# A change to a kernel

A Trainium2 kernel in Tile. Each change is traced through the code before it is run; then its result is given, and at the end why.

## The inputs

From the reference program:

~~~python
D_MODEL = 1024
BATCH = 1
SEQ = 1024
DEPTH = 1
DN_HEADS = 8
DN_HEAD_DIM = 128
DN_W = DN_HEADS * DN_HEAD_DIM
DN_CONV = 4
DN_CHUNK = 64
NSA_HEADS = 16
NSA_GROUPS = 4
NSA_REP = NSA_HEADS // NSA_GROUPS
NSA_HEAD_DIM = 64
NSA_W = NSA_HEADS * NSA_HEAD_DIM
NSA_KV_W = NSA_GROUPS * NSA_HEAD_DIM
CMP_LEN = 32
CMP_STRIDE = 16
CMP_HIDDEN = 2 * NSA_HEAD_DIM
SLC_LEN = 64
SLC_TOPK = 8
WINDOW = 256
ATT_QBLK = 128
SLC_QBLK = 64
D_FF = 4 * D_MODEL
IN_WIDTH = 4 * DN_W + 2 * DN_HEADS + NSA_W + 6 * NSA_KV_W + 3 * NSA_HEADS + 2 * D_MODEL
EPS = 1e-6
NEG = -1e30
FORCE = 1e9
kernel_name = "hybrid_gdn_nsa_parallel_block"
_drawn_inputs = setup_inputs
def setup_inputs(seed: int = 0) -> dict:
    key = jax.random.key(seed)
    ks = jax.random.split(key, 24)
    f32 = jnp.float32
    L = DEPTH
    def nrm(k, shape, scale):
        return jax.random.normal(k, shape, f32) * scale
    def gain(k, n):
        return 1.0 + 0.02 * jax.random.normal(k, (L, n), f32)
    dt = jnp.exp(jax.random.uniform(ks[4], (L, DN_HEADS), f32, math.log(1e-3), math.log(1e-1)))
    flat = CMP_LEN * NSA_HEAD_DIM
    return {
        "x": nrm(ks[0], (BATCH, SEQ, D_MODEL), 1.0),
        "norm_mix": gain(ks[1], D_MODEL),
        "w_in": nrm(ks[2], (L, D_MODEL, IN_WIDTH), D_MODEL ** -0.5),
        "dn_conv": nrm(ks[3], (L, DN_CONV, 3 * DN_W), DN_CONV ** -0.5),
        "dn_a_log": jnp.log(jax.random.uniform(ks[5], (L, DN_HEADS), f32, 1.0, 16.0)),
        "dn_dt_bias": dt + jnp.log(-jnp.expm1(-dt)),
        "dn_out_norm": gain(ks[6], DN_HEAD_DIM),
        "nsa_q_norm": gain(ks[7], NSA_HEAD_DIM),
        "nsa_k_norm_cmp": gain(ks[8], NSA_HEAD_DIM),
        "nsa_k_norm_slc": gain(ks[9], NSA_HEAD_DIM),
        "nsa_k_norm_win": gain(ks[10], NSA_HEAD_DIM),
        "cmp_pos_k": nrm(ks[11], (L, CMP_LEN, NSA_HEAD_DIM), 0.1),
        "cmp_w1_k": nrm(ks[12], (L, flat, CMP_HIDDEN), flat ** -0.5),
        "cmp_w2_k": nrm(ks[13], (L, CMP_HIDDEN, NSA_HEAD_DIM), CMP_HIDDEN ** -0.5),
        "cmp_pos_v": nrm(ks[14], (L, CMP_LEN, NSA_HEAD_DIM), 0.1),
        "cmp_w1_v": nrm(ks[15], (L, flat, CMP_HIDDEN), flat ** -0.5),
        "cmp_w2_v": nrm(ks[16], (L, CMP_HIDDEN, NSA_HEAD_DIM), CMP_HIDDEN ** -0.5),
        "w_proj_dn": nrm(ks[17], (L, DN_W, D_MODEL), DN_W ** -0.5),
        "w_proj_nsa": nrm(ks[18], (L, NSA_W, D_MODEL), NSA_W ** -0.5),
        "w_out": nrm(ks[19], (L, D_MODEL, D_MODEL), D_MODEL ** -0.5),
        "norm_mlp": gain(ks[20], D_MODEL),
        "w_up": nrm(ks[21], (L, D_MODEL, D_FF), D_MODEL ** -0.5),
        "w_down": nrm(ks[22], (L, D_FF, D_MODEL), D_FF ** -0.5),
    }
def setup_inputs(seed=0):
    import zlib
    import numpy as np
    out = dict(_drawn_inputs(seed))
    spreads = {}
    factors = {'norm_mix': 4.202,
     'dn_out_norm': 8.0,
     'nsa_q_norm': 8.0,
     'nsa_k_norm_cmp': 107.304,
     'nsa_k_norm_slc': 24.492,
     'nsa_k_norm_win': 25.612,
     'cmp_pos_k': 8.0,
     'cmp_pos_v': 26.704,
     'norm_mlp': 12.792}
    for name, (base, spread) in spreads.items():
        noise = np.random.default_rng([zlib.crc32(name.encode()), seed]).standard_normal(out[name].shape)
        drawn = base * np.exp(spread * noise) if base else spread * noise
        out[name] = __import__('jax').numpy.asarray(drawn.astype(out[name].dtype))
    for name, factor in factors.items():
        out[name] = (out[name] * factor).astype(out[name].dtype)
    return out
~~~

## The kernel

This version passes the check below. Parts that the changes do not touch are left out, as marked.

~~~python
from contextlib import ExitStack
from types import SimpleNamespace
import numpy as np
import concourse.bass as bass
import concourse.tile as tile
from concourse import mybir
from concourse._compat import with_exitstack
F32 = mybir.dt.float32
F32R = mybir.dt.float32r
BF16 = mybir.dt.bfloat16
AF = mybir.ActivationFunctionType
OP = mybir.AluOpType
AX = mybir.AxisListType
PSUM = bass.MemoryType.PSUM
DRAM = bass.MemoryType.DRAM
S = 1024
D = 1024
NT = 8
NDN = 8
NG = 4
NCMP = 63
DFF = 4096
EPS = 1e-6
BIG = 1e35
FLT_MIN = 1.17549435e-38
ASTR = 128 * 128 + 128
# ... lines 27 to 33 stand in the diff
    f = np.float32
    p = np.arange(128)[:, None]
    c = np.arange(128)[None, :]
    same = (p // CH) == (c // CH)
    ident = (p == c).astype(f)
    tri = (same & (p <= c)).astype(f)
    blk = same.astype(f)
    i, j = p % CH, np.arange(CH)[None, :]
    m1 = np.where(j < i, 0, 1e30).astype(f)
    m2 = np.where(i <= j, 0, -1e30).astype(f)
    l1 = ((i // 32 == j // 32) & (i // 16 != j // 16)).astype(f)
    l2 = (i // 32 != j // 32).astype(f) + 0 * m1
    d = p + 896 - np.arange(1024)[None, :]
    msel = np.where(d >= 0, 0, BIG).astype(f)
    d = p + 256 - np.arange(384)[None, :]
    mwin = np.where((d >= 0) & (d < 256), 0, BIG).astype(f)
# ... lines 50 to 58 stand in the diff
    hot = ((((p >= 80) & (p < 92)) | ((p >= 96) & (p < 112))) & (p % 4 == r)).astype(f)
    anyv = (pos[:, :, 0] >= 31).astype(f)
    j = np.arange(16)[None, None, :]
    bt = pos // 64
    forced = (j == 0) | (j == bt)
    okm = ((j <= bt) & ~forced).astype(f).reshape(128, 128)
    addm = np.where(forced, 1e9, np.where(j <= bt, 0.0, -1e30)).astype(f).reshape(128, 128)
    def far(pos):
        v = np.stack([-f(slope(h)) * (pos - 512).astype(f) for h in range(16)]).reshape(4, 4, -1)
        out = []
        for _ in range(3):
            hi = (v.view(np.uint32) & np.uint32(0xFFFFF000)).view(f)
            out.append(hi)
            v = v - hi
        return np.concatenate(out, 1)
    kx = np.zeros((4, 2, 64, 1024), f)
    kx[:, 0, 0:16] = np.where(np.arange(1024)[None] // 64 == np.arange(16)[:, None], 1e30, 0)
    kx[:, :, 16:28] = far(np.arange(1024))[:, None]
    kx[:, 0, 49:64:2] = kx[:, 0, 1:16:2]
    kx[:, 1, 48:64] = kx[:, 0, 0:16]
    for br in range(2):
        for hl in range(2):
            kx[:, br, 32 + 8 * hl + 4 * br:36 + 8 * hl + 4 * br] = -1.0
    kcc = np.zeros((4, 32, 256), f)
# ... lines 83 to 89 stand in the diff
        for k in names:
            at[k] = (i, o, parts[k].shape[1])
            o += parts[k].shape[1]
        packs.append(np.ascontiguousarray(np.concatenate([parts[k] for k in names], axis=1)))
    return packs, at, kx, kcc
def prep(I):
    f = np.float32
    I = {k: np.asarray(v, dtype=f) for k, v in I.items()}
    con = np.ascontiguousarray
    def units(w, n):
        k, c = w.shape
# ... lines 101 to 103 left out
    gt = w[:, 6720:8768]
    sm = np.concatenate([w[:, 4096:4112], w[:, 6672:6720]], 1)
    nb = np.concatenate([w[:, 5648:5904], w[:, 6160:6416], w[:, 5904:6160], w[:, 6416:6672], w[:, 4112:5136]], 1)
    nb = nb.reshape(4, 2, 128, 8, 256).transpose(3, 0, 2, 1, 4)
    pn = I["w_proj_nsa"][0].reshape(4, 2, 2, 64, 1024).transpose(0, 2, 1, 3, 4).reshape(1024, 1024)
    conv = I["dn_conv"][0].T.reshape(24, 128, 4).transpose(1, 0, 2).reshape(128, 96)
    twice = [np.concatenate([I[n][0], I[n][0]])[:, None] for n in ("nsa_q_norm", "nsa_k_norm_slc", "nsa_k_norm_win")]
    cst, _, kx, kcc = constants()
    cols = np.concatenate([I["norm_mix"][0].reshape(8, 128).T, I["norm_mlp"][0].reshape(8, 128).T,
                           I["dn_out_norm"][0][:, None]] + twice + [conv], 1)
    rows = np.concatenate([I["dn_a_log"][0], I["dn_dt_bias"][0], I["nsa_k_norm_cmp"][0]])[None]
    cw1, cpos = [], []
    for n in ("k", "v"):
        cw1.append(I["cmp_w1_" + n][0].reshape(4, 4, 128, 128).transpose(0, 2, 1, 3))
        cpos.append(I["cmp_pos_" + n][0].reshape(16, 128).T)
# ... lines 119 to 121 left out
    return dict(
        x=con(I["x"][0].T.reshape(8, 128, 1024)), w_dn=units(dn, 32), w_gt=units(gt, 16), w_sm=units(sm, 1)[0], w_cp=units(w[:, 5136:5648], 4), w_nb=con(nb),
        w_pd=units(I["w_proj_dn"][0], 8), w_pn=units(pn, 8), w_o=units(I["w_out"][0], 8), w_u=units(I["w_up"][0], 32),
        w_d=con(wd), cols=con(cols), rows=con(rows), cw1=con(cw1), cpos=con(cpos), cw2=con(cw2),
        cst0=cst[0], cst1=cst[1], cst2=cst[2], kx=kx, kcc=kcc)
@with_exitstack
def body(ctx: ExitStack, tc: tile.TileContext, A, out):
    nc = tc.nc
    V, SC, GP, PE, SY = nc.vector, nc.scalar, nc.gpsimd, nc.tensor, nc.sync
    _, AT, _, _ = constants()
    PL, stacks = SimpleNamespace(), {}
    def pool(n, bufs=1, side="left", **kw):
        stacks[n] = ExitStack()
        setattr(PL, n, stacks[n].enter_context(tc.tile_pool(name=n, bufs=bufs, side=side, **kw)))
    def bank(n, bufs):
        pool(n, bufs, space=PSUM)
    def shut(*names):
        for n in names:
            stacks.pop(n).close()
    cp = ctx.enter_context(tc.tile_pool(name="consts", bufs=1))
    wp = ctx.enter_context(tc.tile_pool(name="wp", bufs=1))
    pool("cq")
    dr = ctx.enter_context(tc.tile_pool(name="scratch", bufs=1, space=DRAM))
    def f(ap):
        return ap.bitcast(F32) if ap.dtype == F32R else ap
    def act(o, i, fn=AF.Copy, **kw):
        return SC.activation(o, i, fn, **kw)
    def mm(o, l, r, start, stop):
        return PE.matmul(o, l, r, start=start, stop=stop, skip_group_check=True)
    def dup(ap, n):
        p = ap.shape[0]
        return ap.rearrange("p (n d) -> p n d", n=n).unsqueeze(2).to_broadcast([p, n, 2, 64])
    def split(src, hi, lo):
        act(hi, src)
        V.tensor_tensor(lo, src, f(hi), OP.subtract)
    def gemm(ps, ks):
        n = len(ks)
        for i, (lh, ll, rh, rl) in enumerate(ks):
            mm(ps, lh, rh, i == 0, False)
            mm(ps, lh, rl, False, False)
            mm(ps, ll, rh, False, i == n - 1)
# ... lines 163 to 171 stand in the diff
    bank("ga", 1)
    bank("gb", 1)
    for n in "tsc":
        bank("p" + n, 2)
    ctx.enter_context(tc.tile_pool(name="pad", bufs=1, side="right")).tile([128, 8], F32, name="pad")
    pool("hp", side="right")
    pool("pb", side="right")
    pool("pa")
    xs = []
    sm_raw = PL.pa.tile([128, 8, 64], F32, name="smr")
    SY.dma_start(sm_raw, A["w_sm"])
    cols = cp.tile([128, A["cols"].shape[1]], F32, name="cols")
    SY.dma_start(cols, A["cols"])
    for half in range(2):
        for k in range(8):
            xs.append(PL.pa.tile([128, 512], F32, name=f"x{half}{k}"))
            SY.dma_start(xs[-1], A["x"][k, :, half * 512:(half + 1) * 512])
        if half == 0:
            load_consts(cp, 0)
            cp_raw = [wp.tile([128, 4, 128], F32, name="wr", bufs=3) for _ in range(2)]
            for i in range(2):
                SY.dma_start(cp_raw[i], A["w_cp"][0][:, 4 * i:4 * i + 4])
    ident = K("ident")
    rows = cp.tile([128, A["rows"].shape[1]], F32, name="rows")
    SY.dma_start(rows, A["rows"][0].partition_broadcast(128))
    mhalf = cp.tile([128, 64], F32, name="mhalf")
    GP.memset(mhalf, -0.5)
    def rsqrt(o, ss, scale, eps):
        n = ss.shape[1]
        V.tensor_scalar(o, ss, scale, eps, op0=OP.mult, op1=OP.add)
        GP.tensor_tensor(o, o, mhalf[:ss.shape[0], :n], OP.pow)
    def root_rows(sa, ps, tag, sb, r4, rd=None):
        p = ps.tile([128, 512], F32, name=tag)
        for i in range(4):
            mm(p[:, i:i + 1], sa[:, i * 128:(i + 1) * 128], K("ones")[:, 0:1], True, True)
# ... lines 207 to 209 left out
        V.tensor_tensor(d, ident.unsqueeze(1).to_broadcast([128, 4, 128]),
                        r4.unsqueeze(2).to_broadcast([128, 4, 128]), OP.mult)
        p = ps.tile([128, 512], F32, name=tag)
        mm(p, K("ones"), flat(d), True, True)
        return p
    gcd = dr.tile([8, 1024], F32, name="gcd")
    ond = dr.tile([8, 128, 1024], F32, name="ond")
# ... lines 217 to 223 left out
    asc = [dr.tile([NT, ASTR], F32, name=f"asc{i}") for i in range(2)]
    xzs = [dr.tile([2, NT, ASTR], F32, name=f"xzs{i}") for i in range(2)]
# ... lines 226 to 238 left out
    hh = PL.hp.tile([128, 8, S], F32R, name="hh")
    hl = PL.hp.tile([128, 8, S], F32R, name="hl")
    def proj(ps, ks, half):
        sl = slice(half * 512, (half + 1) * 512)
        gemm(ps, [(ks[k][0], ks[k][1], hh[:, k, sl], hl[:, k, sl]) for k in range(8)])
    HALF = [slice(0, 512), slice(512, 1024)]
    turn_g = [0]
    def gtile(w=512):
        turn_g[0] += 1
        if turn_g[0] % 2:
            return PL.gb.tile([128, w], F32, name="g") if hasattr(PL, "gb") else PL.pT.tile([128, w], F32, name="T")
        return PL.ga.tile([128, w], F32, name="g")
    def flat(ap):
        return ap.rearrange("p a b -> p (a b)")
    due = []
    def at(step, rank, fn, *args):
        due.append((step, rank, len(due), fn, args))
    sm = parts(sm_raw[:, 0:4], 64) + parts(sm_raw[:, 4:8], 64)
    rows_r = PL.hp.tile([128, 2, 512], F32, name="rr")
    col_r = PL.hp.tile([128, 64], F32, name="cr")[:, 0:8]
    def x_part(half, k):
        x = xs[8 * half + k]
        sl = HALF[half]
        act(hh[:, k, sl], x, AF.Copy, scale=cols[:, k:k + 1])
        V.scalar_tensor_tensor(hl[:, k, sl], x, cols[:, k:k + 1], f(hh[:, k, sl]), op0=OP.mult, op1=OP.subtract)
    def x_sums(half):
        sa = [PL.pa.tile([128, 512], F32, name=f"sa{i}") for i in range(2)]
        for k in range(8):
# ... lines 267 to 271 left out
            (GP if half or k >= 4 else V).tensor_tensor(sa[k // 4], sa[k // 4], sq, OP.add)
# ... lines 273 to 281 left out
    def cp_out(u, half, ps):
        x = CX["x", u]
        for q, o in ((slice(0, 64), 0), (slice(64, 128), S - 64)):
            dst = x[q, o:o + S].rearrange("p (l b) -> p b l", b=64)[:, 32 * half:32 * half + 32]
            V.tensor_tensor(dst, by_block(ps[q]), by_block(rows_r[q, half]), OP.mult)
        if half:
            SY.dma_start(x[64:128, 0:S - 64], x[0:64, 64:S])
            SY.dma_start(x[0:64, S:2 * S], x[64:128, S - 64:2 * S - 64])
    CX = {}
    exT = PL.pb.tile([64, S], F32, name="exT")
    CX["x", 0] = PL.pb.tile([128, 2 * S], F32, name="cx")
# ... lines 293 to 295 left out
    proj(p_sm, sm, 0)
# ... lines 297 to 300 left out
    proj(p_cp, CX["w", 0], 0)
    x_root(0, sa)
    small_out(0, p_sm)
    cp_out(0, 0, p_cp)
    sa = x_sums(1)
    p_sm, p_cp = [PL.pc.tile([128, 512], F32, name="c") for _ in range(2)]
    proj(p_sm[0:64], sm, 1)
    proj(p_cp, CX["w", 0], 1)
    x_root(1, sa)
# ... lines 310 to 316 stand in the diff
    ek = PL.cq.tile([128, 8, NT], F32, name="ek")
    beta = PL.cq.tile([128, 8, NT], F32, name="beta")
    hbeta = PL.cq.tile([128, 8, NT], F32, name="hbeta")
    beg = PL.cq.tile([128, 8, NT], F32, name="beg")
    def gating():
        pb = PL.pb
        ext = PL.pt.tile([128, NT, 64], F32, name="tp")
        for t in range(NT):
            PE.transpose(ext[:, t, :], exT[:, t * 128:(t + 1) * 128], ident[:64, :64])
        act(gates, ext[:, :, 16:64], AF.Tanh, scale=0.5)
# ... lines 327 to 343 stand in the diff
        V.tensor_scalar(hbeta, th, 0.25, 0.25, op0=OP.mult, op1=OP.add)
        xa = pb.tile([128, 8, NT], F32, name="xa")
        V.tensor_tensor(xa, ext[:, :, 8:16].rearrange("p t h -> p h t"),
                        rows[:, 8:16].unsqueeze(2).to_broadcast([128, 8, NT]), OP.add)
        e = pb.tile([128, 8, NT], F32, name="e")
        V.scalar_tensor_tensor(e, xa, -1.0, xa, op0=OP.mult, op1=OP.max)
        act(e, e, AF.Exp, scale=-1.0)
        na = pb.tile([128, 8], F32, name="na")
        act(na, rows[:, 0:8], AF.Exp)
        V.tensor_scalar(na, na, -1.0, None, op0=OP.mult)
        s1 = pb.tile([128, 8, NT], F32, name="s1")
        V.tensor_scalar(s1, e, 2.0, None, op0=OP.add)
        V.reciprocal(s1, s1)
        V.tensor_tensor(s1, s1, e, OP.mult)
        s2 = pb.tile([128, 8, NT], F32, name="th")
        V.tensor_tensor(s2, s1, s1, OP.mult)
        ln = pb.tile([128, 8, NT], F32, name="ln")
# ... lines 361 to 363 left out
        V.scalar_tensor_tensor(ln, ln, 1.0, s1, op0=OP.add, op1=OP.mult)
        V.tensor_scalar(ln, ln, 2.0, None, op0=OP.mult)
        V.scalar_tensor_tensor(ln, xa, 0.0, ln, op0=OP.max, op1=OP.add)
        V.tensor_tensor(ln, ln, na.unsqueeze(2).to_broadcast([128, 8, NT]), OP.mult)
        pg = PL.pc.tile([128, 64], F32, name="c")
        mm(pg, K("tri"), ln.rearrange("p h t -> p (h t)"), True, True)
        act(gc, pg.rearrange("p (h t) -> p h t", t=NT))
        pg = PL.pc.tile([128, 64], F32, name="c")
        mm(pg, K("blk"), ln.rearrange("p h t -> p (h t)"), True, True)
        V.tensor_tensor(ek, pg.rearrange("p (h t) -> p h t", t=NT), gc, OP.subtract)
        act(ek, ek, AF.Exp)
        act(eg, gc, AF.Exp)
        V.tensor_tensor(beg, beta, eg, OP.mult)
        pg = PL.pc.tile([64, 128], F32, name="c")
        PE.transpose(pg, gc.rearrange("p h t -> p (h t)"), ident)
        gct = pb.tile([64, 128], F32, name="gct")
        act(gct, pg)
        SY.dma_start(gcd.rearrange("h (t k) -> (h t) k", k=128), gct)
    kcb = PL.cq.tile([128, NG, 128], F32, name="kcb")
    vcb = PL.cq.tile([128, NG, 128], F32, name="vcb")
    def cp_prep(u):
        CX["w", u] = unit(A["w_cp"][u])
    def cp_rows(u, half):
        if half == 0:
            CX["x", u] = PL.pb.tile([128, 2 * S], F32, name="cx")
        ps = gtile()
        proj(ps, CX["w", u], half)
        cp_out(u, half, ps)
    def cmp_load(v):
        pos = PL.pb.tile([128, 16], F32, name="pos", bufs=2)
        SY.dma_start(pos, A["cpos"][v])
        CX["pos", v] = pos
        CX["w2", v] = PL.pb.tile([128, 64], F32, name="w2", bufs=2)
        SY.dma_start(CX["w2", v], A["cw2"][v])
    def cmp_hidden(u, i):
# ... lines 399 to 401 left out
        SY.dma_start(w1, A["cw1"][v, i])
        if i == 0:
            CX["h", u] = PL.ps.tile([128, 2, NCMP], F32, name="s")
        for j in range(4):
            l = 8 * i + 2 * j
            o = 64 * (l % 16) + l // 16
            mm(CX["h", u], w1[:, j, :], x.rearrange("p (g c) -> p g c", g=2)[:, :, o:o + NCMP],
               i == 0 and j == 0, i == 3 and j == 3)
        if u % 2 == 0:
            if i == 0:
                CX["pb", v] = PL.pb.tile([128, 4, 128], F32, name="pb")
            p = CX["pb", v]
            t_ = PL.pb.tile([128, 4, 128], F32, name="pt")
            V.tensor_tensor(t_ if i else p, w1,
                            CX["pos", v][:, 4 * i:4 * i + 4].unsqueeze(2).to_broadcast([128, 4, 128]), OP.mult)
            if i:
                V.tensor_tensor(p, p, t_, OP.add)
    def cmp_act(u):
        pb = PL.pb
        bp = PL.pc.tile([128, 1], F32, name="c")
        for j in range(4):
            mm(bp, CX["pb", u][:, j, :], K("ones")[:, 0:1], j == 0, j == 3)
        bias = pb.tile([128, 1], F32, name="bias", bufs=2)
        V.tensor_copy(bias, bp)
        a = pb.tile([128, 2, 2, NCMP], F32, name="ga", bufs=1)
        for i in range(2):
            act(a[:, i], CX["h", 2 * u + i], AF.Identity, bias=bias)
        b = pb.tile([128, 2, 2, NCMP], F32, name="gb", bufs=1)
# ... lines 430 to 433 left out
        act(b, b, AF.Tanh, scale=float(np.float32(np.sqrt(2 / np.pi))))
# ... lines 435 to 437 left out
    def cmp_out(u):
        pb = PL.pb
        pc = PL.pc.tile([128, 4, 64], F32, name="c")
        for o in (0, 64) if u else (0,):
            for g in range(NG):
                mm(pc[o:o + NCMP, g, :], CX["b", u][:, g // 2, g % 2, :], CX["w2", u], True, True)
        if u == 1:
            GP.memset(vcb, 0.0)
            for o in (0, 64):
                act(vcb[o:o + NCMP, :, o:o + 64], pc[o:o + NCMP], AF.Copy, scale=0.5)
            return
        kr = pb.tile([64, 4, 64], F32, name="ga")
        act(kr[:NCMP], pc[:NCMP], AF.Copy, scale=0.5)
        sq = pb.tile([64, 4, 64], F32, name="gb")
        V.tensor_tensor(sq[:NCMP], kr[:NCMP], kr[:NCMP], OP.mult)
        ss = pb.tile([64, 4], F32, name="kss")
        V.tensor_reduce(ss[:NCMP], sq[:NCMP], axis=AX.X, op=OP.add)
# ... lines 455 to 503 left out
    def t4(name, bufs, n=128):
        return pd.tile([128, 4, n], F32, name=name, bufs=bufs)
    def t2(name, bufs):
        return PL.p2.tile([128, 4, 128], F32, name=name, bufs=bufs)
# ... lines 508 to 510 left out
    Q2 = [slice(0, 64), slice(64, 128)]
# ... lines 512 to 547 left out
    def head(h, s0):
        H = {}
# ... lines 550 to 577 left out
        def k_natural(half):
            sl = S4[half]
# ... lines 580 to 588 left out
        def k_turn(half):
            sl = S4[half]
# ... lines 591 to 623 left out
        def blocks():
# ... lines 625 to 627 left out
            X = xi[:, 0]
# ... lines 629 to 708 left out
        def chunk(c):
# ... lines 710 to 722 left out
            if c < 15:
                p2 = PL.pc.tile([128, 128], F32, name="c")
                mm(p2, H["ke", half][:, i, :], vn, True, True)
                H["S"] = Sn = PL.p2.tile([128, 128], F32, name="St", bufs=2)
# ... lines 727 to 741 left out
        def out_turn(half):
# ... lines 743 to 748 left out
            SY.dma_start(odd[h, :, half * 512:(half + 1) * 512], flat(of))
        at(s0 - 2, 2, decay_rows)
        for i, s in enumerate((1, 0, 2, 3)):
# ... lines 752 to 777 left out
    def fill_rows(src, dst):
# ... lines 779 to 781 left out
        def go(half):
# ... lines 783 to 786 left out
            act(x, x, AF.Tanh, scale=0.5)
            SY.dma_start(dst[:, half * 512:(half + 1) * 512], x)
        return prep, [lambda s, i=i: at(s, 1, go, i) for i in range(2)]
    def fill_nb(u):
        w, X = [], {}
        def prep():
            for kp in range(4):
                wr = wp.tile([128, 2, 256], F32, name="wr", bufs=3)
                SY.dma_start(wr, A["w_nb"][u, kp])
# ... lines 796 to 798 left out
                w.append((wh, wl))
        def go(t):
            tk = slice(t * 128, (t + 1) * 128)
# ... lines 802 to 805 left out
            act(x, ps, AF.Copy, scale=col_r[:, t:t + 1])
# ... lines 807 to 809 left out
            sq = flat(t4("tmp", 1))[:, 0:256]
            act(sq, x, AF.Square)
            ss = PL.p2.tile([128, 4], F32, name="fss", bufs=2)
            V.tensor_reduce(ss, sq.rearrange("p (a b) -> p a b", a=4), axis=AX.X, op=OP.add)
            rsqrt(ss, ss, 1.0 / 64, EPS)
            x4 = x.rearrange("p (a b) -> p a b", a=4)
            V.tensor_tensor(x4, x4, ss.unsqueeze(2).to_broadcast([128, 4, 64]), OP.mult)
            X[t] = x
        def turn(t):
            tk = slice(t * 128, (t + 1) * 128)
            x = X.pop(t)
            pt = PL.pt.tile([128, 2, 128], F32, name="tp")
            for i in range(2):
                PE.transpose(pt[:, i, :], x[:, i * 128:(i + 1) * 128], ident)
            o = PL.p2.tile([128, 2, 128], F32, name="fo", bufs=2)
            if u < 2:
                act(o, pt, AF.Copy, scale=cols[:, 18 + u:19 + u])
            else:
                act(o, pt, AF.Copy, scale=qcol)
# ... lines 829 to 837 left out
    gts = [fill_rows(A["w_gt"][u], gtd[u]) for u in range(16)]
    s = 10
    for h in range(NDN):
        head(h, s)
        last = s
        s += 8
        fills = gts if h == 7 else nbs[6:] if h == 6 else [nbs[h], gts.pop(0)]
# ... lines 845 to 848 left out
                s += 1
    END, FULL = last + 24, last + 28
    def tail_b():
        shut("pb")
        pool("pf", side="right")
        pool("p2", side="right")
        for i in range(2):
            vns.append(PL.p2.tile([128, 128], F32, name=f"vn{i}", bufs=1))
            GP.memset(vns[i], 0.0)
# ... lines 858 to 864 stand in the diff
        shut("pf", "hp")
        pool("pr", side="right")
# ... lines 867 to 887 stand in the diff
        V.tensor_copy(far, raw)
        QC = [[pn.tile([128, 4, 128], F32R, name=f"qc{i}{j}") for j in range(4)] for i in range(2)]
        for t in range(8):
            a = QC[t // 4][t % 4]
            V.tensor_copy(a[64:96], hot[64:96])
            V.tensor_copy(a[96:128].rearrange("p r (h c) -> p r h c", h=2), K("edge")[96:128, 2 * t:2 * t + 2]
                          .unsqueeze(1).unsqueeze(3).to_broadcast([32, 4, 2, 64]))
        nsp = [pn.tile([128, 80], F32, name=f"nsp{i}") for i in range(2)]
        for a in nsp:
            GP.memset(a, 0.0)
# ... lines 898 to 909 stand in the diff
        ks, kd, _ = kk[g]
        sl = slice(c * 512, (c + 1) * 512)
        src = nsd[4 + g // 2:8:2, 64 * (g % 2):64 * (g % 2) + 64, sl].rearrange("b p t -> p b t")
        ra, rb = [PL.pn.tile([128, 2, 512], F32, name=n) for n in ("ra", "rb")]
        SY.dma_start(ra[0:64], src)
        SY.dma_start(ra[64:128], A["kx"][g, :, :, sl].rearrange("b p t -> p b t"))
        SY.dma_start(rb[0:64], src)
        SY.dma_start(rb[64:128], src)
        act(ks[:, :, sl], ra)
        act(kd[:, :, sl], rb)
# ... lines 920 to 926 stand in the diff
        src = nsd[8 + 2 * g:10 + 2 * g, :, t * 128:(t + 1) * 128].rearrange("a (r d) t -> d (a r) t", r=2)
        SY.dma_start(raw[0:64], src)
        SY.dma_start(raw[64:128], src)
        return raw
    def g2(ap):
        return ap.rearrange("p a b -> p (a b)")
    def at3(when, fn, *args):
        if when < 0:
# ... lines 935 to 940 stand in the diff
        gt = gates[:, t, 12 * g:12 * g + 12].rearrange("p (r c) -> p r c", c=3)
        spans = []
        for br in range(2):
            t0 = 0 if br == 0 else max(0, t - 2)
            spans.append((t0, t + 1 - t0))
        def load():
            if t == 0:
                keys(g)
            X["qr"] = queries(g, t)
            X["qn"] = qn = PL.pn.tile([128, 2, 128], F32, name="qn", bufs=2)
            SY.dma_start(qn, nsd[8 + 2 * g:10 + 2 * g, :, t * 128:(t + 1) * 128].rearrange("a p t -> p a t"))
        def parts():
            qr = X["qr"]
            X["qd"] = qd = PL.pn.tile([128, 4, 128], F32R, name="qd", bufs=5)
            act(qd, qr)
            act(qc()[0:64], qr[0:64])
            V.tensor_tensor(qd[64:128], qr[64:128], f(qd[64:128]), OP.subtract)
# ... lines 958 to 981 stand in the diff
                V.scalar_tensor_tensor(pp, pc, FLT_MIN, pc, op0=OP.is_ge, op1=OP.mult)
                V.tensor_tensor(pp, pp, rc.unsqueeze(2).to_broadcast([128, 4, 64]), OP.mult)
                V.scalar_tensor_tensor(pp, pp, FLT_MIN, pp, op0=OP.is_ge, op1=OP.mult)
                pr = PL.pn.tile([128, 16, 4], F32, name="pr", bufs=2)
                V.tensor_reduce(pr.rearrange("p a b -> p (a b)"), pp.rearrange("p r c -> p c r"), axis=AX.X, op=OP.add)
                im = PL.pn.tile([128, 16], F32, name="im", bufs=2)
                V.tensor_reduce(im, pr[:, :, 0:3], axis=AX.X, op=OP.add)
                V.scalar_tensor_tensor(im, pr[:, :, 3], 0.5, im, op0=OP.mult, op1=OP.add)
                V.scalar_tensor_tensor(im[:, 1:16], pr[:, 0:15, 3], 0.5, im[:, 1:16], op0=OP.mult, op1=OP.add)
                V.tensor_tensor(im, im, okm[:, t, :], OP.mult)
                V.tensor_tensor(im, im, addm[:, t, :], OP.add)
                m8 = PL.pn.tile([128, 8], F32, name="m8", bufs=2)
                V.max(m8, im)
                V.match_replace(im, m8, im, -3e38)
# ... lines 996 to 1010 stand in the diff
        def cmp_part():
            p = X["pT"]
            X["pT"] = pT = PL.pn.tile([128, 2, 128], F32, name="PT", bufs=2)
# ... lines 1014 to 1027 stand in the diff
            if "mx" not in X:
                X["mx"] = PL.pn.tile([128, 2, 4], F32, name="mx", bufs=2)
                if t >= 4:
                    X["mx2"] = PL.pn.tile([128, 4], F32, name="mx2", bufs=2)
            ps = PL.pS.tile([128, 512], F32, name="S")
            mm(ps[:, :w], qc()[0:96, r, :], kk[g][0][0:96, br, t0 * 128 + a:t0 * 128 + b], True, True)
            mask = msel[:, 128 * (7 - t):] if br == 0 else mwin[:, 128 * (3 - n):]
            junk = PL.pn.tile([128, 512], F32, name="junk", bufs=2)
            o = X["mx2"][:, r:r + 1] if a else X["mx"][:, br, r:r + 1]
            V.tensor_tensor_reduce(junk[:, :w], ps[:, :w], mask[:, a:b], 1.0, 3e38, OP.add, OP.min, o)
        def peaks():
            mx = X["mx"]
            if t >= 4:
                V.tensor_tensor(mx[:, 0], mx[:, 0], X["mx2"], OP.min)
            mt = mts[i % 2]
# ... lines 1043 to 1049 stand in the diff
            for r in range(4):
                act(qc()[96:112, r, :], p[96:112], AF.Copy, scale=hot[96:112, r, 0:1])
        def weights(br, k):
            ks, kd, vv = kk[g]
            kt = slice(k * 128, (k + 1) * 128)
            ps = PL.pT.tile([128, 4, 128], F32, name="T")
            mm(g2(ps), kd[:, br, kt], g2(X["qd"]), True, False)
# ... lines 1057 to 1101 stand in the diff
            at3(i - 1.5, keys_half, g, 1)
        at3(i - 3.2, parts)
        at3(i - 2.75, cmp_scores)
        at3(i - 2.5, cmp_choose)
        at3(i - 2.2, cmp_turn)
        at3(i - 2.1, cmp_part)
        at3(i - 1.95, cmp_values)
        at3(i - 1.85, cmp_out)
        if t >= 4:
            at3(i - 1.7, choice)
            at3(i - 1.6, choice_rows)
        pk = []
        for br in range(2):
            n = spans[br][1]
            cut = [0, n] if n <= 4 else [0, (n + 1) // 2, n]
            pk += [(br, r, a * 128, b * 128) for a, b in zip(cut, cut[1:]) for r in range(4)]
        for j, args in enumerate(pk):
            at3(i - 1.47 + 1.0 * j / len(pk), peak, *args)
        at3(i - 0.42, peaks)
        at3(i - 0.3, peak_rows)
        at3(i - 0.2, peak_set)
        tiles = [(0, k) for k in [t] + list(range(t))]
        tiles += [(1, k) for k in [t, t - 2, t - 1] if k >= 0]
        n = len(tiles)
        lag = min(0.3, 2.5 / n)
        for j, (br, k) in enumerate(tiles):
# ... lines 1128 to 1139 stand in the diff
        for k in range(0, 8, 2):
            raw = PL.pn.tile([128, 2, 512], F32, name="ra" if k % 4 else "rb")
            SY.dma_start(raw, odd[k:k + 2, :, half * 512:half * 512 + 512].rearrange("a p t -> p a t"))
            split(raw, oh[:, k:k + 2], ol[:, k:k + 2])
    def dn_weights(half, c):
        D_["w", half, c] = unit(A["w_pd"][c])
    def dn_part(half, c, j):
        oh, ol = D_["o", half]
        ks = D_["w", half, c]
        if j == 0:
            D_["y"] = PL.ga.tile([128, 512], F32, name="g")
        for k in (2 * j, 2 * j + 1):
            mm(D_["y"], ks[k][0], oh[:, k], k == 0, False)
            mm(D_["y"], ks[k][0], ol[:, k], False, False)
            mm(D_["y"], ks[k][1], oh[:, k], False, k == 7)
    def dn_gate(half, c):
        sl = slice(half * 512, half * 512 + 512)
        th = PL.pr.tile([128, 512], F32, name="th", bufs=1)
        SY.dma_start(th, gtd[c, :, sl])
        V.scalar_tensor_tensor(th, th, 1.0, D_["y"], op0=OP.add, op1=OP.mult)
        SY.dma_start(mxd[c, :, sl], th)
    seq = [(g, t) for g in range(NG) for t in range(8)]
    for half in range(2):
        at3(0.2 + 16 * half, dn_rows, half)
        for c in range(8):
            e = 1.5 + 2 * (8 * half + c)
            if half and c >= 6:
                e = 22 + 2 * c
            at3(e - 0.5, dn_weights, half, c)
            for j in range(4):
                at3(e + j / 2, dn_part, half, c, j)
            at3(e + 1.8, dn_gate, half, c)
# ... lines 1172 to 1177 stand in the diff
    pool("pw", 4)
    pool("py", 4)
    shut("po", "pm", "pT", "pS", "ga", "pr")
    pool("pf", 4, side="right")
    bank("pq", 4)
    def big(right):
        return (PL.pf if right else PL.pe).tile([128, 8, 512], F32R, name="big")
    def t512(p, name, bufs=None):
        return p.tile([128, 512], F32, name=name, **({} if bufs is None else dict(bufs=bufs)))
    rows_o, mixes, ks = [], [], {}
    for half in range(2):
        rows_o.append([PL.py.tile([128, 8, 512], F32R, name="o") for _ in range(2)])
        mixes.append([big(True) for _ in range(2)])
    def ns_rows(half):
        for k in range(8):
            raw = t512(PL.pw, "a11")
            SY.dma_start(raw, ond[k, :, HALF[half]])
            split(raw, rows_o[half][0][:, k], rows_o[half][1][:, k])
    def ns_merge(c, half):
        if c not in ks:
            ks[c] = unit(A["w_pn"][c])
# ... lines 1199 to 1203 left out
        py = t512(PL.pq, "V")
        gemm(py, [(*ks[c][k], oh[:, k], ol[:, k]) for k in range(8)])
        V.scalar_tensor_tensor(th, th, 1.0, py, op0=OP.add, op1=OP.mult)
        GP.tensor_tensor(md, md, th, OP.add)
        act(mh[:, c], md, AF.Copy, scale=0.5)
# ... lines 1209 to 1219 left out
    def out_proj(half, c):
        mh, ml = mixes[half]
        if half == 0 or c >= CB:
            ks[c] = unit(A["w_o"][c])
        x = t512(PL.p5, "c", 8) if half else t512(PL.pw, "a12" if c < 4 else "a21")
        x1[half].append(x)
        SY.dma_start(x, A["x"][c, :, HALF[half]])
        ps = t512(PL.pq, "V")
# ... lines 1228 to 1233 left out
        else:
            sq = t512(PL.pw, "tmp", 2)
            act(sq, x, AF.Square)
            (V if half else GP).tensor_tensor(sums[half], sums[half], sq, OP.add)
    def root(half):
        return root_rows(sums[half], PL.pq, "Q", PL.pw, PL.p5.tile([128, 4], F32, name="r4", bufs=1), 2)
    def sub(o, a, b, eng=None):
        (eng or GP).tensor_tensor(o, a, b, OP.subtract)
    R = {}
# ... lines 1243 to 1245 left out
    def norm_first(r):
        R["raw"] = raw = f(big(False))
        R["B11"], R["B21"] = big(True), big(True)
        for k in range(8):
            V.scalar_tensor_tensor(raw[:, k], x1[0][k], cols[:, 8 + k:9 + k], r, op0=OP.mult, op1=OP.mult)
            parts_of("B21" if k >= 4 else "B11", raw[:, k], k % 4)
    def norm_second(r):
        raw = R["raw"]
        R["T2"], R["T3"] = big(True), big(True)
        b12, b22, t = [], [], []
        def head(j):
            b12.append(t512(PL.p5, "b", 4))
            V.scalar_tensor_tensor(b12[j], x1[1][j], cols[:, 8 + j:9 + j], r, op0=OP.mult, op1=OP.mult)
            sub(raw[:, j], b12[j], raw[:, j], V)
            b22.append(t512(PL.p5, "c", 8))
            V.scalar_tensor_tensor(b22[j], x1[1][4 + j], cols[:, 12 + j:13 + j], r, op0=OP.mult, op1=OP.mult)
        def second(j):
            t.append(t512(PL.p5, "c", 8))
            sub(t[j], b22[j], raw[:, j], V)
# ... lines 1265 to 1275 left out
        for j in range(4):
            sub(raw[:, 4 + j], raw[:, 4 + j], t[j])
            parts_of("T4", raw[:, 4 + j], j)
        yield
        for j in range(4):
            parts_of("T1", raw[:, j], j)
        R["B22"] = big(False)
        for j in range(4):
            parts_of("B22", b22[j], j, GP)
# ... lines 1285 to 1341 left out
    def up_mm(n, p):
# ... lines 1343 to 1350 left out
        for k in range(4):
            ck = slice(k * 128, (k + 1) * 128)
            first, last = k == 0 and p in (1, 2, 4, 5), k == 3
# ... lines 1354 to 1490 left out
def kernel(**inputs):
# ... lines 1492 to 1495 left out
    A, feed = {}, {}
    for n in _INS:
        feed[f"in_{n}_dram"] = arrays[n]
        A[n] = nc.dram_tensor(f"in_{n}_dram", arrays[n].shape, F32, kind="ExternalInput").ap()
# ... lines 1500 to 1504 left out
~~~

## The check

Each version is built for the chip and then run in the instruction-level simulator with its race detector on. The run must end, and the outputs must be finite and agree with the reference within bounds. A version can fail by a data race, a semaphore race, a deadlock, NaN or inf, wrong values, a read of memory that it has not written, or a refusal by the build. The simulator fills memory that was never written with NaN and refuses most reads of bytes that still belong to an earlier tile. Tile gives a tile its slot at its first write; tiles of one tag take their slots in the order in which the code first writes them, while other ready work may be reordered; a deadlock over slots is found when the kernel is built.

## Change 1, to the kernel above

~~~diff
--- before.py
+++ after.py
@@ -27,7 +27,7 @@
 CH = 64
 WB = 5
 CONST = (("ident", "tri", "blk", "ones", "anyv"), ("m1", "m2", "l1", "l2"),
-         ("msel", "mwin", "mcmp", "okm", "addm", "hot", "capd", "capw", "edge"))
+         ("msel", "mwin", "okm", "addm", "hot", "gsel", "edge", "mcmp"))
 def slope(h):
     return float(np.float32(2.0 ** (-8.0 * (h + 1) / 16)))
 def constants():
@@ -50,9 +50,7 @@
     pos = np.arange(8)[None, :, None] * 128 + p[:, :, None]
     cc = np.arange(64)[None, None, :]
     mcmp = np.where((pos >= cc * 16 + 31) & (cc < NCMP), 0, BIG).astype(f).reshape(128, 512)
-    c64 = np.arange(64)[None, :]
-    capd = np.where(p % 64 <= c64, 0, 1e30).astype(f)
-    capw = np.where(p % 64 > c64, 0, 1e30).astype(f)
+    gsel = ((p // 32 == np.arange(4)[None, :]) & (p % 32 < 3)).astype(f)
     th = np.arange(16)[None, :]
     edge = np.where(th % 2, p - 112 == 2 * (th // 2 - 2), p - 112 == th + 1).astype(f)
     r = np.arange(512)[None, :] // 128
@@ -83,7 +81,7 @@
     kcc[:, 0:3] = far(np.arange(64) * 16 + 31).reshape(4, 3, 256)
     kcc = kcc.reshape(128, 256)
     parts = dict(ident=ident, tri=tri, blk=blk, ones=np.ones((128, 128), f), m1=m1, m2=m2, l1=l1, l2=l2, msel=msel,
-                 mwin=mwin, mcmp=mcmp, hot=hot, capd=capd, capw=capw, edge=edge, anyv=anyv, okm=okm, addm=addm)
+                 mwin=mwin, mcmp=mcmp, hot=hot, gsel=gsel, edge=edge, anyv=anyv, okm=okm, addm=addm)
     packs, at = [], {}
     for i, names in enumerate(CONST):
         o = 0
@@ -163,9 +161,9 @@
     cst = {}
     def load_consts(pool, i):
         n = f"cst{i}"
-        w = A[n].shape[1]
+        w = A[n].shape[1] if i < 2 else AT["mcmp"][1]
         cst[i] = pool.tile([128, (w + 63) // 64 * 64 if i == 2 else w], F32, name=n, bufs=1)[:, 0:w]
-        SY.dma_start(cst[i], A[n])
+        SY.dma_start(cst[i], A[n][:, 0:w])
     def K(n):
         i, o, w = AT[n]
         return cst[i][:, o:o + w]
@@ -310,7 +308,6 @@
     small_out(1, p_sm[0:64])
     cp_out(0, 1, p_cp)
     shut("pa")
-    gq = PL.cq.tile([128, 2, NT, NG, 8], F32, name="gq")
     gates = PL.cq.tile([128, NT, 48], F32, name="gates")
     gc = PL.cq.tile([128, 8, NT], F32, name="gc")
     eg = PL.cq.tile([128, 8, NT], F32, name="eg")
@@ -327,17 +324,6 @@
         V.tensor_scalar(gates, gates, 0.5, 0.5, op0=OP.mult, op1=OP.add)
         gv = gates.rearrange("p t (h c) -> p t h c", c=3)
         V.tensor_tensor(gv[:, :, :, 0], gv[:, :, :, 0], K("anyv").unsqueeze(2).to_broadcast([128, 8, 16]), OP.mult)
-        for qb in range(4):
-            sl = pb.tile([128, 4, 32], F32, name="sl", bufs=2)
-            V.tensor_copy(sl, ident[:, 32 * qb:32 * qb + 32].unsqueeze(1).to_broadcast([128, 4, 32]))
-            pg = PL.ps.tile([128, NT, 4, 4, 3], F32, name="s")
-            mm(pg.rearrange("p t g r c -> p (t g r c)"), sl.rearrange("p a b -> p (a b)"),
-               gates.rearrange("p t c -> p (t c)"), True, True)
-            for hf in range(2):
-                for br in range(2):
-                    o = slice(64 * hf, 64 * hf + 64)
-                    V.tensor_copy(gq[o, br, :, :, qb::4].rearrange("p t g a -> p (t g) a"),
-                                  pg[o, :, :, 2 * hf:2 * hf + 2, br + 1].rearrange("p t g a -> p (t g) a"))
         th = pb.tile([128, 8, NT], F32, name="th")
         act(th, ext[:, :, 0:8].rearrange("p t h -> p h t"), AF.Tanh, scale=0.5)
         V.tensor_scalar(beta, th, 0.5, 0.5, op0=OP.mult, op1=OP.add)
@@ -858,7 +844,7 @@
     def tail_c():
         shut("pc", "ps", "pt", "gb", "pd", "p2")
         del PL.gb
-        for n, b in (("S", 2), ("T", 2), ("m", 2), ("o", 1)):
+        for n, b in (("S", 2), ("T", 2), ("m", 1), ("o", 2)):
             bank("p" + n, b)
         pool("pn")
     def tail_d():
@@ -867,21 +853,26 @@
     at(14, -9, tail_b)
     at(END, -9, tail_c)
     at(FULL + 0.95, -9, tail_d)
-    msel = mwin = mcmp = okm = addm = hot = ones = identb = capd = capw = onesr = far = QC = nsp = mts = O = None
+    msel = mwin = mcmp = okm = addm = hot = identb = capd = capw = maskb = gsel = far = QC = nsp = mts = M = O = None
     def sparse_setup():
-        nonlocal msel, mwin, mcmp, okm, addm, hot, ones, identb, capd, capw, onesr, far, QC, nsp, mts, O
+        nonlocal msel, mwin, mcmp, okm, addm, hot, identb, capd, capw, maskb, gsel, far, QC, nsp, mts, M, O
         pn = PL.pn
         load_consts(pn, 2)
         msel, mwin = K("msel"), K("mwin")
-        mcmp = K("mcmp").rearrange("p (t c) -> p t c", t=8)
         okm = K("okm").rearrange("p (t c) -> p t c", t=8)
         addm = K("addm").rearrange("p (t c) -> p t c", t=8)
         hot = K("hot").rearrange("p (r q) -> p r q", r=4)
-        ones = K("ones")
-        onesr = pn.tile([128, 128], F32R, name="onesr")
-        identb, capd, capw = [pn.tile([128, w], BF16, name=f"cb{i}") for i, w in enumerate((128, 64, 64))]
-        for o, n in ((identb, "ident"), (capd, "capd"), (capw, "capw"), (onesr, "ones")):
-            V.tensor_copy(o, K(n))
+        identb, capd, capw = [pn.tile([128, 128], BF16, name=f"cb{i}") for i in range(3)]
+        V.tensor_copy(identb, K("ident"))
+        for o, sign, base in ((capd, 1, 0), (capw, -1, -1)):
+            GP.memset(o, 0.0)
+            GP.affine_select(o, o, [[sign, 128]], OP.is_ge, 1e30, base=base, channel_multiplier=-sign)
+        maskb = pn.tile([128, 8, 64], BF16, name="maskb")
+        raw = pn.tile([128, 512], F32, name="junk", bufs=2)
+        SY.dma_start(raw, A["cst2"][:, AT["mcmp"][1]:])
+        V.tensor_copy(flat(maskb), raw)
+        gsel = pn.tile([128, 64], F32R, name="gsel")[:, 0:NG]
+        V.tensor_copy(gsel, K("gsel"))
         raw = pn.tile([128, 256], F32, name="junk", bufs=2)
         SY.dma_start(raw, A["kcc"])
         far = pn.tile([128, 256], F32R, name="far")
@@ -898,12 +889,14 @@
         mts = [pn.tile([128, 112], F32R, name=f"mts{i}") for i in range(2)]
         for a in mts:
             V.tensor_copy(a, nsp[0][:, 0:1].to_broadcast([128, 112]))
-        O = PL.po.tile([128, 2, 256], F32, name="o")
+        O = [PL.po.tile([128, 4, 128], F32, name="o") for _ in range(2)]
+        M = PL.pm.tile([128, 2, 256], F32, name="m")
     def keys(g):
         p = PL.pr if g % 2 else PL.pn
         ks = p.tile([128, 2, S], F32R, name="ks")
         kd = p.tile([128, 2, S], F32R, name="kd")
-        vv = p.tile([128, NT, 2, 64], F32, name="vv")
+        vv = p.tile([128, NT, 2, 128], F32, name="vv")
+        GP.memset(vv[:, :, :, 64:65], 1.0)
         kk[g] = ks, kd, vv
         keys_half(g, 0)
     def keys_half(g, c):
@@ -920,7 +913,7 @@
         V.tensor_tensor(kd[0:64, :, sl], rb[0:64], f(kd[0:64, :, sl]), OP.subtract)
     def values_of(g):
         for br in range(2):
-            SY.dma_start(kk[g][2][:, :, br, :],
+            SY.dma_start(kk[g][2][:, :, br, 0:64],
                          nvd[br, :, 64 * g:64 * g + 64].rearrange("(t p) c -> p t c", p=128))
     def queries(g, t):
         raw = PL.pn.tile([128, 4, 128], F32, name="qraw", bufs=3)
@@ -935,6 +928,20 @@
             when = max(1.6 * when, 1e-3 * when - 4.9)
         at(FULL + 1 + when, 0.5, fn, *args)
     kk = {}
+    turn_m = [0]
+    def mtile(rows, *shape):
+        turn_m[0] += 1
+        n = int(np.prod(shape))
+        t = M[0:rows, turn_m[0] % 2, 0:n]
+        return t.rearrange("p (a b) -> p a b", a=shape[0]) if len(shape) == 2 else t
+    times, ends = [], []
+    def finish_items():
+        for e, join, turn_out, turn_store, br in ends:
+            e = min([x for x in times if x >= e], default=e) + 1e-6
+            at3(e + 0.08, join, br)
+            if br:
+                at3(e + 0.3, turn_out)
+                at3(e + 0.4, turn_store)
     def item(i, g, t):
         X = {}
         adds = V if i == 31 else GP
@@ -958,24 +965,22 @@
         def qc():
             return QC[t // 4][t % 4]
         def cmp_scores():
-            psc = PL.pm.tile([128, 4, 64], F32, name="m")
-            o = slice(32 * g, 32 * g + 3)
-            mm(g2(psc), onesr[o], far[o], True, False)
+            psc = mtile(128, 4, 64)
+            mm(g2(psc), gsel[:, g:g + 1].to_broadcast([128, 128]), far, True, False)
+            mm(psc, identb, maskb[:, t:t + 1, :].to_broadcast([128, 4, 64]), False, False)
             for a in range(2):
                 mm(g2(psc[:, 2 * a:2 * a + 2, :]), X["qn"][:, a, :], kcb[:, g, :], False, True)
             pc = PL.pn.tile([128, 4, 64], F32, name="pc", bufs=4)
             mx = PL.pn.tile([128, 4], F32, name="cmx", bufs=2)
             sm = PL.pn.tile([128, 4], F32, name="csm", bufs=2)
+            V.tensor_reduce(mx, psc, axis=AX.X, op=OP.min)
             for r in range(4):
                 o = 2 * (r % 2) + r // 2
-                V.tensor_tensor_reduce(pc[:, o, :], psc[:, r, :], mcmp[:, t, :], 1.0, 3e38,
-                                       OP.add, OP.min, mx[:, o:o + 1])
-            for r in range(4):
-                act(pc[:, r, :], pc[:, r, :], AF.Exp, scale=-1.0, bias=mx[:, r:r + 1], accum_out=sm[:, r:r + 1])
+                act(pc[:, o, :], psc[:, r, :], AF.Exp, scale=-1.0, bias=mx[:, r:r + 1], accum_out=sm[:, o:o + 1])
             X["pc"], X["sm"] = pc, sm
         def cmp_choose():
             pc, sm = X["pc"], X["sm"]
-            rc = PL.pn.tile([128, 4], F32, name="rc", bufs=2)
+            rc = PL.pn.tile([128, 4], F32, name="rc", bufs=4)
             V.reciprocal(rc, sm)
             if t >= 4:
                 pp = PL.pn.tile([128, 4, 64], F32, name="pp", bufs=2)
@@ -996,15 +1001,15 @@
                 V.tensor_scalar(nsp[t % 2][:, 64:80], im, -2e38, None, op0=OP.is_gt)
             V.tensor_tensor(rc.rearrange("p (b a) -> p b a", b=2), rc.rearrange("p (b a) -> p b a", b=2),
                             gt.rearrange("p (a b) c -> p b a c", a=2)[:, :, :, 0], OP.mult)
-            V.tensor_tensor(pc, pc, rc.unsqueeze(2).to_broadcast([128, 4, 64]), OP.mult)
+            X["rc"] = rc
         def choice():
-            X["ch"] = p = PL.pm.tile([80, 128], F32, name="m")
+            X["ch"] = p = mtile(80, 128)
             PE.transpose(p, nsp[t % 2], ident)
         def choice_rows():
             p = X["ch"]
             act(qc()[64:80], p[64:80].unsqueeze(1).to_broadcast([16, 4, 128]))
         def cmp_turn():
-            p = PL.pm.tile([128, 2, 128], F32, name="m")
+            p = mtile(128, 2, 128)
             for b in range(2):
                 PE.transpose(p[:, b, :], g2(X["pc"][:, 2 * b:2 * b + 2, :]), ident)
             X["pT"] = p
@@ -1014,14 +1019,14 @@
             act(pT, p)
         def cmp_values():
             pT = X["pT"]
-            p = PL.pm.tile([128, 256], F32, name="m")
+            p = mtile(128, 256)
             for b in range(2):
-                mm(p[:, b * 128:(b + 1) * 128], vcb[:, g, :], pT[:, b, :], True, True)
+                mm(p[:, b * 128:(b + 1) * 128], pT[:, b, :], vcb[:, g, :], True, True)
             X["acc"] = p
         def cmp_out():
-            p = X["acc"]
-            X["acc"] = acc = PL.pn.tile([128, 256], F32, name="acc", bufs=4)
-            act(acc, p)
+            p = X["acc"].rearrange("p (a b) -> p a b", a=4)
+            X["acc"] = acc = PL.pn.tile([128, 4, 64], F32, name="acc", bufs=4)
+            V.tensor_tensor(acc, p, X["rc"].unsqueeze(2).to_broadcast([128, 4, 64]), OP.mult)
         def peak(br, r, a, b):
             t0, n = spans[br]
             w = b - a
@@ -1043,7 +1048,7 @@
             V.tensor_copy(mt[:, 96:104], g2(mx))
             V.tensor_tensor(mt[:, 104:112], g2(mx), f(mt[:, 96:104]), OP.subtract)
         def peak_rows():
-            X["pk"] = p = PL.pm.tile([112, 128], F32, name="m")
+            X["pk"] = p = mtile(112, 128)
             PE.transpose(p, f(mts[i % 2]), ident)
         def peak_set():
             p = X["pk"]
@@ -1057,45 +1062,34 @@
             cap = capd if k == t else capw if br == 1 and k == t - 2 else None
             mm(g2(ps), ks[:, br, kt], g2(qc()), False, cap is None)
             if cap is not None:
-                for q in Q2:
-                    mm(ps[q, :, q], identb[q, q], cap[q].unsqueeze(1).to_broadcast([64, 4, 64]), False, True)
-            P = PL.pr.tile([128, 4, 128], F32, name="P", bufs=5)
+                mm(ps, identb, cap.unsqueeze(1).to_broadcast([128, 4, 128]), False, True)
+            P = PL.pr.tile([128, 4, 128], F32, name="P", bufs=6)
             act(P, ps, AF.Exp, scale=-1.0)
             X[br, k] = P
-            if spans[br][1] == 1:
-                X["sum", br] = P
-            elif ("sum", br) in X:
-                adds.tensor_tensor(X["sum", br], X["sum", br], P, OP.add)
-            elif ("one", br) in X:
-                X["sum", br] = s = PL.pr.tile([128, 4, 128], F32, name=f"sum{br}", bufs=2 - br)
-                adds.tensor_tensor(s, X.pop(("one", br)), P, OP.add)
-            else:
-                X["one", br] = P
         def values(br, k, first, last):
             vv = kk[g][2]
             P = X.pop((br, k))
-            for hf in range(2):
-                mm(O[hf * 64:hf * 64 + 64, br], vv[:, k, br, :], g2(P[:, 2 * hf:2 * hf + 2, :]), first, last)
-        def total(br):
-            X["tot", br] = p = PL.pm.tile([128, 2, 128], F32, name="m")
-            for hf in range(2):
-                mm(p[hf * 64:hf * 64 + 64], ones[:, 0:64], g2(X["sum", br][:, 2 * hf:2 * hf + 2, :]), True, True)
-        def share(br):
-            b = PL.pr.tile([128, 256], F32, name="bs", bufs=3)
-            V.transpose(b, g2(X["tot", br]))
-            c = PL.pr.tile([128, 16], F32, name="coef", bufs=4)[:, 0:8]
-            V.reciprocal(c, b[:, 0::32])
-            V.tensor_tensor(c, c, gq[:, br, t, g], OP.mult)
-            X["bs", br] = b = PL.pr.tile([128, 256], F32, name="bs", bufs=3)
-            V.transpose(b, c.unsqueeze(2).to_broadcast([128, 8, 32]))
+            for r in range(4):
+                for q in Q2:
+                    mm(O[br][q, 2 * (r % 2) + r // 2, 0:65], P[:, r, q], vv[:, k, br, 0:65], first, last)
         def join(br):
-            b = X["bs", br]
-            V.tensor_tensor(b, O[:, br], b, OP.mult)
+            o = O[br]
+            c = PL.pr.tile([128, 64], F32, name="coef", bufs=2)[:, 0:4]
+            V.reciprocal(c, o[:, :, 64])
+            V.tensor_tensor(c.rearrange("p (b a) -> p b a", b=2), c.rearrange("p (b a) -> p b a", b=2),
+                            gt.rearrange("p (a b) c -> p b a c", a=2)[:, :, :, br + 1], OP.mult)
+            b = PL.pr.tile([128, 4, 64], F32, name="bs", bufs=2)
+            V.tensor_tensor(b, o[:, :, 0:64], c.unsqueeze(2).to_broadcast([128, 4, 64]), OP.mult)
             acc = X["acc"]
-            GP.tensor_tensor(acc, acc, b, OP.add)
-            if br == 1:
-                SY.dma_start(ond[2 * g:2 * g + 2, :, t * 128:(t + 1) * 128].rearrange("a p q -> p a q"),
-                             acc.rearrange("p (a q) -> p a q", a=2))
+            adds.tensor_tensor(acc, acc, b, OP.add)
+        def turn_out():
+            X["out"] = p = mtile(128, 2, 128)
+            for b in range(2):
+                PE.transpose(p[:, b, :], g2(X["acc"][:, 2 * b:2 * b + 2, :]), ident)
+        def turn_store():
+            o = PL.pr.tile([128, 2, 128], F32, name="ot", bufs=2)
+            act(o, X["out"])
+            SY.dma_start(ond[2 * g:2 * g + 2, :, t * 128:(t + 1) * 128].rearrange("a p q -> p a q"), o)
         at3(i - 5, load)
         if t == 0:
             at3(i - 2.3, values_of, g)
@@ -1128,12 +1122,12 @@
             at3(i + j / n, weights, br, k)
             first = j == 0 or tiles[j - 1][0] != br
             last = j == n - 1 or tiles[j + 1][0] != br
-            at3(i + j / n + lag, values, br, k, first, last)
+            j0 = j - (0 if br == 0 else t + 1)
+            e = i + (j + (j0 % 2 == 0 and not last)) / n + lag
+            times.append(e)
+            at3(e, values, br, k, first, last)
             if last:
-                e = i + j / n + lag
-                at3(e + 0.07, total, br)
-                at3(e + 0.15, share, br)
-                at3(e + 0.25, join, br)
+                ends.append((e, join, turn_out, turn_store, br))
     D_ = {}
     def dn_rows(half):
         D_["o", half] = oh, ol = [PL.pr.tile([128, 8, 512], F32R, name=n) for n in ("oh", "ol")]
@@ -1172,6 +1166,7 @@
     at(END, -8, sparse_setup)
     for i, (g, t) in enumerate(seq):
         item(i, g, t)
+    finish_items()
     for e in sorted(due, key=lambda e: e[:3]):
         e[3](*e[4])
     shut("pn", "cq")
~~~

### Trace

1. Hunks in order.
 - CONST: `capd`, `capw` go, `gsel` enters, `mcmp` moves last in pack 2; `load_consts(pn, 2)` stops before it.
 - Gating: `gq` and its matmuls go.
 - `tail_c`: PSUM tag `m` 2 to 1, `o` 1 to 2.
 - `sparse_setup`: `capd`/`capw` become 128 wide by `affine_select`; `maskb` and `gsel` are new; `O` becomes two [128,4,128] tiles and `M` one [128,2,256] tile.
 - `keys`/`values_of`: `vv` gets width 128 with a column of ones at 64.
 - `mtile`, `finish_items`: halves of `M` handed out in turn; joins scheduled later.
 - `cmp_scores` to `cmp_out`: mask by matmul, `rc` applied after the values, output query-major.
 - `weights`, `values`, `join`, `turn_out`, `turn_store`: one cap matmul; eight value matmuls per tile; the denominator is column 64.

2. Constants. Widths are msel 1024, mwin 384, okm 128, addm 128, hot 512, gsel 4, edge 16, then mcmp 512. `A["cst2"][:, AT["mcmp"][1]:]` is therefore exactly 512 columns, copied through the 512-wide `junk` tile into `maskb`, [128,8,64]. `gsel[:, g]` is 1 on rows 32g to 32g+2, and `far` is F32R from `kcc`, whose rows outside `kcc[:, 0:3]` are zero; the full contraction equals the old three-row one. Closed.

3. Caps. `capd` keeps 0 where c - p >= 0, so a key later than its query gets 1e30. `capw` keeps 0 where -1 - c + p >= 0, that is p > c, which is c + 256 - p < 256 for tile t-2. The new off-diagonal 64-blocks obey the same causal or window rule. `identb` times the cap gives 0·1e30 = 0 off the diagonal. Values close.

4. PSUM count: `ga` 1, S 2, T 2, m 1, o 2, which is 8 of 8 banks. `O[br]` is 4·128·4 = 2048 bytes, exactly one bank; `M` is 2·256·4 = 2048 bytes, also one. SBUF: `vv` adds 4 KiB in each of two pools, while `gq` (2 KiB), the sums (6 KiB) and about 2.5 KiB of pack 2 leave. Other tiles are left out, so no total can be formed.

5. Can a half of `M` be handed out again before its reader? Two further `mtile` calls must fall between writer and reader. By fraction of an item: cmp_values .05 to .15, scores .25 (read inside the same function), choice .3 to .4, peak_rows .7 to .8, cmp_turn .8 to .9. `turn_out` runs at e + 0.3: for t=0, n=2, e = i+.5+.3, giving 1.1; t=1, n=4, gives 1.35; t=4, n=8, gives 1.475; t=7, n=11, gives about 1.436. No window holds two foreign calls: at t=0 the order is values .05 (A), turn_out .1 (B), cmp_out .15, turn_store .2, scores .25 (A). The compression for `when < 0` is monotone. Closed by the alternation `turn_m[0] % 2`.

6. Bits within `M`. `cmp_scores` opens a group with `True, False` and continues with `False`. A transpose into the other half clears the bank's bits. In written order the four matmuls stand together, so nothing intervenes; a scheduler that moved a ready transpose between them would lose far and mask. `M` is one tile in one bank, where Tile gives TensorE accesses queue order, so the four stay together.

7. Compression branch. `pc[:, o]`, with o = 2(r%2) + r//2, holds unscaled exponentials, and `sm[:, o]` matches. `mm(p[:, b*128:...], pT[:, b, :], vcb[:, g, :], True, True)` gives queries by two heads of 64, in slot order 2b + a. `rc`, multiplied by the gate viewed as `p b a c`, has the same order. Each group is one complete matmul, so the second's start clears bits but not data. Both `rc` and `acc` have four buffers over a 0.65-item and a longer span respectively, ordered by Tile. Closed.

8. Who writes column 64? `GP.memset(vv[:, :, :, 64:65], 1.0)` in `keys`; the values DMA writes `0:64`, a disjoint range. `vv[:, k, br, 0:65]` reads written bytes only. `join` reads `o[:, :, 0:64]` and `o[:, :, 64]`, all covered by the matmuls. Each VectorE instruction has one PSUM input. Closed.

9. Order of `join` against the next item's write of `O[br]`. At t=7, br 0's last value is at i + 7/11 + .227 and its join .08 later, about i + .94; the next br 0 write is after i + 1. br 1's join is at about i + 1.22, and the next br 1 write comes after the next item's br 0 tiles. For next t=0 it is at i + 1.8. The delayed pairs share a key and keep index order. Closed.

10. Accumulation in `O[br]`:
 `for r in range(4): for q in Q2: mm(O[br][q, 2 * (r % 2) + r // 2, 0:65], P[:, r, q], vv[:, k, br, 0:65], first, last)`.
 Question: do four groups open at once survive in one bank? For q = 0:64 the quadrants are 0 and 1; slots for r = 0,1,2,3 are 0,2,1,3, all in the same 2 KiB. The Trainium skill's page "PSUM — Partial Sum Buffer" states that a start clears the written-bits of the entire bank over the quadrants written, and that a later matmul without it overwrites where the bit is clear.

11. By hand, t=1, br=0, tiles k = 1 then 0.
 - k=1, `first` True: r=0 writes columns 0..64 of slot 0 and sets their bits. r=1 starts, clears slot 0's bits, writes slot 2. r=2 clears slot 2's, writes slot 1. r=3 clears slot 1's, writes slot 3. Only slot 3 has bits.
 - k=0, `first` False: r=0, 1 and 2 find clear bits and overwrite; r=3 adds.
 Slots 0, 1 and 2 lose the diagonal tile, numerator and denominator alike. q = 64:128 does the same in quadrants 2 and 3. At t=0 one tile per branch exists and nothing is lost. At t=7, six later tiles accumulate correctly after the overwrite, but the first is still gone. br=1 loses its tile k = t likewise. `skip_group_check=True` only silences a check. The old `values` had one 256-column matmul per quadrant pair, so it had no such overlap.

12. What do the lost tiles do to the numbers? `peaks` takes its extreme over the whole span, the diagonal included, so the surviving sum has no guaranteed term near 1. The gains are scaled by 8 (`nsa_q_norm`) and 24.492 (`nsa_k_norm_slc`): with normalised 64-wide rows the dot product has a spread near 8·24.5·8 = 1568, about 196 if the usual 1/8 is applied (the line making `qcol` is left out). At t=1 a gap above about 104 between the diagonal's best key and every key of tile 0 is common over 128 queries and many heads; then every `P` entry of tile 0 underflows to 0.

13. In such a row, slot column 64 holds 0. `V.reciprocal(c, o[:, :, 64])` gives inf, the gate keeps it inf, and `o[:, :, 0:64]` times it is 0·inf = NaN. `acc` takes the NaN, `turn_out` passes it through a transpose by matmul, and `ond` carries it to the projection. Rows without total underflow can be finite but wrong.

14. Weighing. The bit clearing of steps 10 and 11 is fixed by PE order and is met on every schedule for t >= 1. The loss would otherwise be plain wrong values, but the zero denominators of step 13 should put inf and NaN into the output first. Remaining doubt is whether the simulator clears bits bank-wide. Forecast: the version fails with non-finite values.

Verdict before the run: it produces NaN or inf (chance of passing: 20 in 100).

### Result

The version produced NaN or inf.

~~~text
NonfiniteError: coef_11923 has 76 nonfinite elements, 14.84375%
~~~

## Trying a fix

Steps 10, 11 and 13 found it: `coef` is the [128, 4] output of `V.reciprocal` in `join`, and 76 of its 512 elements are 14.84375%. A repair can let only the first matmul per bank and quadrant start; `r == 0` marks it for both halves `q`.

~~~diff
--- before.py
+++ after.py
@@ -1072,5 +1072,5 @@
             for r in range(4):
                 for q in Q2:
-                    mm(O[br][q, 2 * (r % 2) + r // 2, 0:65], P[:, r, q], vv[:, k, br, 0:65], first, last)
+                    mm(O[br][q, 2 * (r % 2) + r // 2, 0:65], P[:, r, q], vv[:, k, br, 0:65], first and r == 0, last)
         def join(br):
             o = O[br]
~~~

With `r == 0` alone starting, each quadrant pair is cleared once per item and branch; the other three slots find clear bits and overwrite, and every later tile adds. No space or bank count changes. The eight matmuls write one bank of one tile, `O[br]`, so queue order should keep the start in front. Wrong values or a race that the early stop hid remain possible. Chance of passing: 83 in 100.

The patched version passed the check.

The run confirms that the one changed line clears the message. The patched version was not run on a chip. The patch cures the fault: it adds no wait and gives up no part of the change. That rows underflow to 0 rests partly on the left-out `qcol` line, and no run tested it alone.

## Why change 1 failed

The Trainium skill's PSUM page decides it: a start clears written-bits, not data, over the whole bank and the quadrants written, so a group cleared before its next matmul is overwritten there. Before the change, the branches shared the bank of `O`, but each quadrant pair had one open group, and branch 0 had ended before branch 1 started. By that page, measured on trn2, a chip would lose the first tile of slots 0, 1 and 2 too for t >= 1, with no error raised.

The trace in hindsight. Steps 10 and 11 decided it and hold, and step 13 named the reciprocal that writes `coef`, the tile in the message. Step 12 rested on the left-out line for `qcol` and on an estimate of the spread, so the underflow was a guess, which the non-finite `coef` supports. Step 14's doubt about bank-wide clearing is likely settled for the simulator, since removing three of the four starts sufficed. Step 6's question about the bank of `M` is settled by the printed hunks: Tile gives two TensorE accesses to one bank of one tile queue order, which keeps the four matmuls together, and the passing run shows no loss on its own schedule.

To carry over. When several groups of columns accumulate in one PSUM bank and the same quadrants, check that no matmul there sets start while another group that has begun still has matmuls to come, and that a group begun without start finds its bits clear or its data zero. Replay the written-bits through the second tile.
